# A change to a kernel

A Trainium2 kernel in raw Bass. Each change is traced through the code before it is run; then its result is given, and at the end why.

## The inputs

From the reference program:

~~~python
D_MODEL = 1024
BATCH = 1
SEQ = 256
DEPTH = 1
DEC_BATCH = 1
DEC_SEQ = 1024
PAST_LEN = 256
GRID_W = 64
NA_HEADS = 8
NA_HEAD_DIM = D_MODEL // 16
NA_WIDTH = NA_HEADS * NA_HEAD_DIM
NA_KH = 8
NA_KW = 16
POOL_WINDOWS = (2, 4, 8, 16)
POOL_GROUPS = 4
POOL_WIDTH = D_MODEL // 4
POOL_GROUP_DIM = POOL_WIDTH // POOL_GROUPS
CONV_WIDTH = D_MODEL // 4
CONV_K = 31
N_BRANCH = 3
N_IN = 3 * NA_WIDTH + POOL_WIDTH + 2 * CONV_WIDTH + N_BRANCH * D_MODEL
FFN_HIDDEN = ((8 * D_MODEL + 3 * 256 - 1) // (3 * 256)) * 256
N_MOD = 6
EPS = 1e-6
NEG_INF = -1e30
kernel_name = "hybrid_na_pool_conv_prefix_dit_step"
_drawn_inputs = setup_inputs
def setup_inputs(seed: int = 0) -> dict:
    key = jax.random.key(seed)
    ks = jax.random.split(key, 32)
    def nrm(k, shape, scale):
        return scale * jax.random.normal(k, shape, jnp.float32)
    D = D_MODEL
    kv_shape = (DEC_BATCH, DEPTH, PAST_LEN, NA_HEADS, NA_HEAD_DIM)
    return {
        "x_prompt": nrm(ks[0], (BATCH, SEQ, D), 1.0),
        "x_sample": nrm(ks[1], (DEC_BATCH, DEC_SEQ, D), 1.0),
        "cache_k": nrm(ks[2], kv_shape, 1.0),
        "cache_v": nrm(ks[3], kv_shape, 1.0),
        "c": nrm(ks[4], (DEC_BATCH, D), 1.0),
        "c_ctx": nrm(ks[5], (D,), 1.0),
        "w_mod": nrm(ks[6], (DEPTH, D, N_MOD * D), 0.5 * D ** -0.5),
        "b_mod": nrm(ks[7], (DEPTH, N_MOD * D), 0.02),
        "norm1_g": 1.0 + nrm(ks[8], (DEPTH, D), 0.05),
        "norm2_g": 1.0 + nrm(ks[9], (DEPTH, D), 0.05),
        "w_in": nrm(ks[10], (DEPTH, D, N_IN), D ** -0.5),
        "b_gate": nrm(ks[11], (DEPTH, N_BRANCH * D), 0.02),
        "rpb": nrm(ks[12], (DEPTH, NA_HEADS, 2 * NA_KH - 1, 2 * NA_KW - 1), 0.1),
        "w_oa": nrm(ks[13], (DEPTH, NA_WIDTH, D), NA_WIDTH ** -0.5),
        "w_pool": nrm(ks[14], (DEPTH, POOL_GROUPS, POOL_GROUP_DIM, POOL_GROUP_DIM), POOL_GROUP_DIM ** -0.5),
        "pool_scale": 1.0 + nrm(ks[15], (DEPTH, POOL_WIDTH), 0.05),
        "w_ob": nrm(ks[16], (DEPTH, POOL_WIDTH, D), POOL_WIDTH ** -0.5),
        "w_dw": nrm(ks[17], (DEPTH, CONV_K, CONV_WIDTH), CONV_K ** -0.5),
        "b_dw": nrm(ks[18], (DEPTH, CONV_WIDTH), 0.02),
        "conv_norm_g": 1.0 + nrm(ks[19], (DEPTH, CONV_WIDTH), 0.05),
        "conv_norm_b": nrm(ks[20], (DEPTH, CONV_WIDTH), 0.02),
        "w_oc": nrm(ks[21], (DEPTH, CONV_WIDTH, D), CONV_WIDTH ** -0.5),
        "w_out": nrm(ks[22], (DEPTH, D, D), D ** -0.5),
        "w_gu": nrm(ks[23], (DEPTH, D, 2 * FFN_HIDDEN), D ** -0.5),
        "w_down": nrm(ks[24], (DEPTH, FFN_HIDDEN, D), FFN_HIDDEN ** -0.5),
        "final_g": 1.0 + nrm(ks[25], (D,), 0.05),
    }
def setup_inputs(seed=0):
    import zlib
    import numpy as np
    out = dict(_drawn_inputs(seed))
    spreads = {}
    factors = {'cache_k': 6.071,
     'cache_v': 5.044,
     'norm2_g': 3.706,
     'b_gate': 8.0,
     'rpb': 64.0,
     'pool_scale': 7.856,
     'b_dw': 8.0,
     'conv_norm_g': 8.0,
     'conv_norm_b': 33.991}
    for name, (base, spread) in spreads.items():
        noise = np.random.default_rng([zlib.crc32(name.encode()), seed]).standard_normal(out[name].shape)
        drawn = base * np.exp(spread * noise) if base else spread * noise
        out[name] = __import__('jax').numpy.asarray(drawn.astype(out[name].dtype))
    for name, factor in factors.items():
        out[name] = (out[name] * factor).astype(out[name].dtype)
    return out
~~~

## The kernel

This version passes the check below. Parts that the changes do not touch are left out, as marked.

~~~python
import collections
from contextlib import ExitStack
import numpy as np
import concourse.bass as bass
from concourse import mybir
F32 = mybir.dt.float32
FR = mybir.dt.float32r
ACT = mybir.ActivationFunctionType
ALU = mybir.AluOpType
AX = mybir.AxisListType.X
P = 128
D = 1024
KD = D // P
LAT, CTX, PAST = 1024, 256, 256
T = LAT + CTX
NT = T // P
CHUNKS = ((0, 512), (512, LAT), (LAT, T))
HEADS, DH = 8, 64
NAW = HEADS * DH
# ... lines 20 to 44 left out
WROWS, WCOLS = 12, 32
COL0 = (0, 8, 24, 32)
KIND = (0, 1, 1, 2)
KINDS = 3
SPAN = WCOLS + TCOLS
WINDOWS = len(COL0) * ROWS * WCOLS // P
V_CTX, V_PAST = WINDOWS, WINDOWS + CTX // P
V_BLOCKS = V_PAST + PAST // P
# ... lines 53 to 63 left out
class Pipe:
    def __init__(self, g, ctx):
        nc = g.nc
        sb = lambda name, shape, dt=F32: ctx.enter_context(nc.sbuf_tensor(name, shape, dt))
        sem = lambda name: ctx.enter_context(nc.semaphore(name))
# ... lines 69 to 105 left out
        mm = nc.tensor.matmul(out, w, a[:, k, cols[0]:cols[1]], start=(first and part == 0), stop=(last and part == 2))
# ... lines 107 to 113 left out
def front_engines(g, W, held):
    nc = g.nc
    with ExitStack() as ctx:
        signals = []
        def sem(name):
            signals.append(held.enter_context(nc.semaphore(name)))
            return signals[-1]
        sb = lambda name, shape, dt=F32: ctx.enter_context(nc.sbuf_tensor(name, shape, dt))
# ... lines 122 to 152 left out
        cached_kT = sb("cached_kT", [P, 4, PAST])
# ... lines 154 to 185 left out
        STEPS = 2 * KD
        modp = g.aux[:, 1, 0:2 * 3 * KD]
        banks = g.ps_all[:, 0:2, :]
        ctx_banks = (0, 1, 6, 7)
        RB = (g.ps_all[:, 2, :], g.ps_all[:, 3, :], g.ps_all[:, 5, 0:CTX])
        RB_TILES = ((0, 4), (4, 8), (8, 10))
        rows = g.ps_all[:, 4:8, :].rearrange("p b n -> p (b n)")
        mod_cols = g.ps_all[:, 4, 0:8 * KD]
        SPLIT = (3, 5)
        PAIRS = [(c, f) for c in range(3) for f in range(KD)]
        flip = g.ps_all[:, 4:6, :]
# ... lines 197 to 211 left out
        def sync(sp):
# ... lines 213 to 221 left out
            def load_mod(n):
                if n >= 2:
                    sp.wait_ge(acc_step, STEPS * (n - 1))
# ... lines 225 to 237 left out
            def store_tokens(u):
# ... lines 239 to 244 left out
                for n, kc in enumerate(COL0):
                    for parity in range(2):
                        sp.dma_start(v_windows[n, parity, :, :, col:col + P], vt[parity * GW + kc:parity * GW + kc + WCOLS, 0:LAT // P, :]).then_inc(tok_stored, 16)
# ... lines 248 to 281 left out
            for u in range(MIX):
# ... lines 283 to 291 left out
                if u == 2:
                    sp.wait_ge(ck_out, 2)
                    sp.dma_start(g.d["kT"][:, :, T:T + PAST].rearrange("a p t -> p a t"), cached_kT[:, :, :]).then_inc(ck_stored, 16)
# ... lines 295 to 326 left out
        def tensor(pe):
            def bank(n):
                if n >= RING:
                    pe.wait_ge(*after(n - RING))
                return g.ps_all[:, n % RING, :]
# ... lines 332 to 351 left out
            def modulation(n):
                pe.wait_ge(acc_step, STEPS * (n + 1))
# ... lines 354 to 414 left out
            def turn_ctx(t):
                pe.wait_ge(x_in[len(X_GROUPS) - 1], 16)
                for h in range(2):
# ... lines 418 to 424 left out
                    for f in range(4):
                        mm = nc.tensor.transpose(g.ps_all[:, ctx_banks[m], f * P:(f + 1) * P], x_ctx[:, t, (4 * h + f) * P:(4 * h + f + 1) * P], g.ident[:, :])
# ... lines 427 to 516 left out
        def scalar(act):
# ... lines 518 to 524 left out
            def evacuate(u, c):
                n = JOB["unit", u, c]
                a, b = CHUNKS[c]
                ps = g.ps_all[:, n % RING, :]
# ... lines 529 to 564 left out
            def upper(n):
# ... lines 566 to 569 left out
                else:
# ... lines 571 to 574 left out
                    for p, q, j in token_pieces(a, b):
                        last = nc.scalar.activation(normed[:, n % 3, p - a:q - a], xn[:, f, p:q], ACT.Identity,
                                                    bias=g.mod[:, f, j:j + 1], scale=g.gain[:, 0, f, j:j + 1])
# ... lines 578 to 587 left out
            def square_tile(t):
# ... lines 589 to 591 left out
                nc.scalar.activation(normed[:, :, :].rearrange("p b n -> p (b n)")[:, 0:D], src, ACT.Square,
                                     accum_out=tok[:, 0, t:t + 1]).then_inc(sq_done, 1)
# ... lines 594 to 604 left out
            def root(c):
# ... lines 606 to 609 left out
                nc.scalar.activation(tok[:, 1, a:b], tok[:, 0, a:b], ACT.Sqrt, bias=g.eps[:, 0:1], scale=1.0 / D).then_inc(root_ready, 1)
# ... lines 611 to 617 left out
            def ctx_columns(t):
                for h in range(2):
                    m = 2 * t + h
                    act.wait_ge(ctx_turned, m + 1)
                    nc.scalar.activation(XT[:, 4 * h:4 * h + 4, LAT + t * P:LAT + (t + 1) * P], g.ps_all[:, ctx_banks[m], :].rearrange("p (f n) -> p f n", n=P),
# ... lines 623 to 650 left out
            for u in range(MIX):
# ... lines 652 to 670 left out
                if u == U_VAR:
                    for c in range(3):
# ... lines 673 to 675 left out
                        nc.scalar.activation(sig[:, a:b], g.ps_all[:, n % RING, 0:b - a], ACT.Sqrt, bias=g.eps[:, 0:1], scale=1.0 / CW).then_inc(a_free, 1)
                if u == U_POOL:
                    for t in range(2):
                        for c in range(3):
# ... lines 680 to 682 left out
                            nc.scalar.activation(ppad[:, t, a:b], g.ps_all[:, n % RING, 0:b - a], ACT.Copy,
                                                 scale=g.cols[:, OFF["pool_scale"] + t:OFF["pool_scale"] + t + 1]).then_inc(a_free, 1)
                    split(u + 2)
                if u == 15:
                    for t in range(2):
                        act.wait_ge(ln_step, 1 + 2 * (t + 1))
                        for n, at in ((LAT, 0), (CTX, CCTX)):
                            x = conv[:, t, at:at + n]
                            nc.scalar.activation(x, x, ACT.Silu, bias=g.cols[:, OFF["cn_b"] + t:OFF["cn_b"] + t + 1],
# ... lines 692 to 694 left out
        def vector(dve):
# ... lines 696 to 699 left out
            def modulation(n):
# ... lines 701 to 704 left out
                for k in range(KD):
                    for j in range(2):
# ... lines 707 to 709 left out
                        else:
                            dve.wait_ge(acc_step, STEPS * n + 2 * k + j - 1)
                            nc.vector.scalar_tensor_tensor(acc, w, c, acc, ALU.mult, ALU.add).then_inc(acc_step, 1)
            def glu_out(t, c):
# ... lines 714 to 716 left out
                for _, c0, w, tok in [p for p in PIECES if p[0] == c]:
                    at = padded(tok, HALF, HALF + LAT + HALF)
                    last = nc.vector.tensor_tensor(glu[:, t, at:at + w], g.ps_all[:, n % RING, c0:c0 + w], sig[:, tok:tok + w], ALU.mult)
# ... lines 720 to 749 left out
            def centre():
                for c in range(3):
                    n = JOB["mean", 0, c]
                    dve.wait_ge(done, n + 1)
                    for t in range(2):
                        for _, c0, w, tok in [p for p in PIECES if p[0] == c]:
                            at = padded(tok, 0, CCTX)
                            last = nc.vector.scalar_tensor_tensor(conv[:, t, at:at + w], g.ps_all[:, n % RING, c0:c0 + w], -1.0 / CW, conv[:, t, at:at + w], ALU.mult, ALU.add)
# ... lines 758 to 905 left out
QT = NT
LOCAL = WROWS * WCOLS
PCOLS = LOCAL + PAST
HALVES = ((0, LAT // 2), (LAT // 2, T))
HALF_TILES = (4, QT)
def tile_plan(n):
    return divmod(n, len(COL0)) if n < LAT // P else None
def window_start(row):
    return min(max(row - KH // 2, 0), ROWS - KH)
def blocks(n):
    plan = tile_plan(n)
    if plan is None:
        return [], [(3, V_CTX), (4, V_CTX + 1)]
    half, group = plan
    return [(j, len(COL0) * group + half + j) for j in range(3)], [(3, V_PAST), (4, V_PAST + 1)]
def turned_at(j):
    return j * P if j < 3 else 512 + (j - 3) * P
GATES = 3 * KD
BESIDE = 21
TURN, TIMES = 2, 3
STEPS = HEADS * QT
STEPS_END = STEPS + TIMES
UNIT_PIECES = 3 * KD
LEAD = 2 * UNIT_PIECES
def pieces_before(s):
    return LEAD + (BESIDE * UNIT_PIECES - LEAD) * s // STEPS_END
def chunk_step(q):
    n = KD * (q + 1)
    if n <= LEAD:
        return -1
    return next(s for s in range(STEPS_END) if pieces_before(s + 1) >= n)
class Gates:
    def __init__(self, g, ctx, W):
        sem = lambda name: ctx.enter_context(g.nc.semaphore(name))
        self.W = W
        self.staged = ctx.enter_context(g.nc.sbuf_tensor("gate_rows", [P, 2, CHUNKS[0][1]], F32))
        self.done, self.free, self.stored = sem("gate_done"), sem("gate_free"), (sem("gate_stored0"), sem("gate_stored1"))
        self.rows = g.nc.dram_tensor("gates", (GATES, P, T), F32, kind="Internal").ap()
def attention_engines(g, G, sem, front):
    nc = g.nc
    W, staged = G.W, G.staged
    g_done, g_free, g_stored = G.done, G.free, G.stored
    with ExitStack() as ctx:
        sb = lambda name, shape, dt=F32: ctx.enter_context(nc.sbuf_tensor(name, shape, dt))
        KW_ = T + PAST
        kq_src = sb("kq_src", [P, KW_])
        bias_src = sb("bias_src", [P, 2, WROWS, SPAN])
        QS = sb("QS", [P, 2, T], FR)
        KA = sb("KA", [P, 2, KW_], FR)
        KB = sb("KB", [P, 2, KW_], FR)
        VV = sb("VV", [P, 2, V_BLOCKS, 2 * DH], FR)
        bias = sb("bias", [P, 2, KINDS, LOCAL])
        col_mask = sb("col_mask", [P, KINDS, WCOLS])
        prob = sb("prob", [P, 3, PCOLS])
        PT = sb("PT", [P, 2, 5, 2 * P], FR)
        OT = sb("OT", [P, T])
        OLO = sb("OLO", [64, HALVES[1][1] - HALVES[1][0]])
        st = sb("softmax_cols", [P, 4, 6])
        psG = g.ps_all[:, 0:2, :]
        psS_local, psS_past = g.ps_all[:, 3, 0:LOCAL], g.ps_all[:, 4, 0:PAST]
        psT = g.ps_all[:, 5:7, :].rearrange("p b n -> p (b n)")
        psV = (g.ps_all[:, 2, :], g.ps_all[:, 7, :])
        q_in, k_in, v_in, mask_in = sem("q_in"), sem("k_in"), sem("v_in"), sem("mask_in")
        b_in, b_cleared = (sem("b_in0"), sem("b_in1")), sem("b_cleared")
# ... lines 970 to 977 stand in the diff
        NL = LAT // P
        def b0(s):
            return (s // QT) * NL + min(s % QT, NL)
        def tables_ready(h, half):
            return table_ready, KINDS * (2 * h + half + 1)
        def chunks_ending(s):
            return [q for q in range(3 * BESIDE) if chunk_step(q) == s]
        def units_freed(s):
            return [q // 3 for q in chunks_ending(s) if q % 3 == 2]
        def by_tiles(tiles, tokens):
            return [(tiles[:, n * 2 * P:(n + 1) * 2 * P].rearrange("p (r c) -> p r c", c=TCOLS),
                     tokens[:, 0:LAT].rearrange("p (r c) -> p r c", c=GW)[:, :, n * TCOLS:(n + 1) * TCOLS]) for n in range(len(COL0))] + [
                        (tiles[:, LAT:T], tokens[:, LAT:T])]
        q_rows = g.d["qT"].rearrange("a p t -> (a p) t")
        k_rows = g.d["kT"].rearrange("a p t -> (a p) t")
        out_rows = g.d["branch"].rearrange("a p t -> (a p) t")
        wv = g.d["w_in"].rearrange("(k p) n -> p k n", p=P)
        def sync(sp):
            def load_w(u):
                sp.wait_ge(W.lo_ready, MIX + u)
                col = GATE_COL + (u % 3) * D + (u // 3) * P
                sp.dma_start(W.raw[:, :].rearrange("p (k n) -> p k n", n=P), wv[:, :, col:col + P]).then_inc(W.raw_in, 48)
            def load_k(h):
                if h:
                    sp.wait_ge(v_lo, h)
                for half in range(2):
                    sp.dma_start(kq_src[half * 64:half * 64 + 64, :], k_rows[h * 64:h * 64 + 64, :]).then_inc(k_in, 16)
            def load_q(h):
                sp.wait_ge(k_lo, h + 1)
                for half in range(2):
                    sp.dma_start(kq_src[half * 64:half * 64 + 64, 0:T], q_rows[h * 64:h * 64 + 64, :]).then_inc(q_in, 16)
            def load_b(h, half):
                if h:
                    sp.wait_ge(*tables_ready(h - 1, half))
                else:
                    sp.wait_ge(b_cleared, half + 1)
                for r in range(TROWS):
                    row = TROWS * half + r
                    first = window_start(row)
                    at = first - half * KH // 2
                    sp.dma_start(bias_src[r * TCOLS:(r + 1) * TCOLS, half, at:at + KH, :], rpb_rows(g, h, first - row + KH - 1)).then_inc(b_in[half], 16)
            def load_v(h):
                sp.wait_ge(q_lo, h + 1)
                col = slice(h * DH, (h + 1) * DH)
                for at, src in ((0, g.v_windows), (V_CTX, g.d["v"][LAT:T, :]), (V_PAST, g.d["cache_v"])):
                    part = src[:, col].rearrange("(t p) n -> p t n", p=P)
                    sp.dma_start(v_src[:, at:at + part.shape[1], :], part).then_inc(v_in, 16)
            def store_gate(q):
                u, c = q // 3, q % 3
                a, b = CHUNKS[c]
                sp.wait_ge(g_free, q + 1)
# ... lines 1029 to 1034 left out
            for group, kind in ((0, 0), (1, 1), (3, 2)):
                sp.dma_start(col_mask[:, kind, :], mask_rows(g, group)).then_inc(mask_in, 16)
# ... lines 1037 to 1046 left out
            for s in range(STEPS_END + 1):
                for q in chunks_ending(s - 1):
                    if q >= 4:
                        store_gate(q)
                if s == 0:
                    load_w(3)
                h, n = s // QT, s % QT
                if h + 1 < HEADS:
                    if s == 1 or (n == 0 and h):
                        load_k(h + 1)
                    if n in (1, 4):
                        load_b(h + 1, n // 4)
                    elif n == 3:
                        load_q(h + 1)
                    elif n == 6:
                        load_v(h + 1)
                if n == 9 and h < HEADS:
                    store_out(h, 0)
                if n == TIMES + 1 and h > 0:
                    store_out(h - 1, 1)
                for u in units_freed(s - 3):
                    if 0 < u <= BESIDE - 2:
                        load_w(u + 3)
            store_out(HEADS - 1, 1)
            sp.wait_ge(out_stored, 16 * 2 * HEADS)
            for b in range(2):
                sp.wait_ge(g_stored[b], 16 * ((3 * BESIDE + 1 - b) // 2))
        def tensor(pe):
            def gate_piece(x):
                q, k = x // KD, x % KD
                u, c = q // 3, q % 3
                a, b = CHUNKS[c]
                if k == 0:
                    if c == 0:
                        pe.wait_ge(W.lo_ready, MIX + u + 1)
                    if q >= 2:
                        pe.wait_ge(g_free, q - 1)
                    else:
                        pe.wait_ge(*front.after([n for n in range(len(JOBS)) if n % RING == q][-1]))
                w = slice(k * P, (k + 1) * P)
                mm = products(nc, psG[:, q % 2, 0:b - a], W.hi[:, u % 2, w], W.lo[:, u % 2, w], g.AH, g.AL, k, (a, b), k == 0, k == KD - 1)
                if k == KD - 1:
                    mm.then_inc(g_done, 1)
            def scores(s):
                b, n = s // QT % 2, s % QT
# ... lines 1092 to 1108 stand in the diff
            def turn(s):
                pe.wait_ge(normal, s + 1)
                for bank, bl in enumerate(blocks(s % QT)):
                    if bl:
                        pe.wait_ge(p_lo[bank], b0(s) if bank == 0 else s)
                        for j, _ in bl:
                            mm = nc.tensor.transpose(psT[:, turned_at(j):turned_at(j) + P], prob[:, s % 3, j * P:(j + 1) * P], g.ident[:, :])
                        mm.then_inc(t_done[bank], 1)
            def value(s):
                b, n = s // QT % 2, s % QT
                if n == 0:
                    pe.wait_ge(v_lo, s // QT + 1)
                if n < NL:
                    pe.wait_ge(p_lo[0], b0(s) + 1)
                pe.wait_ge(p_lo[1], s + 1)
                if s >= 2:
                    pe.wait_ge(summed_v, s - 1)
                both = sum(blocks(n), [])
                for m, (j, v) in enumerate(both):
                    mm = nc.tensor.matmul(psV[s % 2][:, 0:2 * P], VV[:, b, v, :], PT[:, s % 2, j, :], start=(m == 0), stop=(m == len(both) - 1))
                mm.then_inc(times_v, 1)
            for x in range(LEAD):
                gate_piece(x)
            for s in range(STEPS_END):
                x0, x1 = pieces_before(s), pieces_before(s + 1)
                if s < STEPS:
                    scores(s)
                for x in range(x0, (x0 + x1) // 2):
                    gate_piece(x)
                if 0 <= s - TURN < STEPS:
                    turn(s - TURN)
                for x in range((x0 + x1) // 2, x1):
                    gate_piece(x)
                if 0 <= s - TIMES < STEPS:
                    value(s - TIMES)
        def scalar(act):
            def split(u):
                act.wait_ge(W.raw_in, 48 * (MIX + u + 1))
                if u >= 2:
                    act.wait_ge(g_done, 3 * (u - 1))
                nc.scalar.activation(W.hi[:, u % 2, :], W.raw[:, :], ACT.Copy).then_inc(W.hi_ready, 1)
            def prepare(what, h):
                b = h % 2
                if what == "k":
                    act.wait_ge(k_in, h * 32 + 32)
                    nc.scalar.activation(KA[:, b, :], kq_src[:, :], ACT.Copy).then_inc(k_hi, 1)
                elif what == "q":
                    act.wait_ge(q_in, h * 32 + 32)
                    for out, src in by_tiles(QS[:, b, :], kq_src):
                        nc.scalar.activation(out, src, ACT.Copy, scale=DH ** -0.5).then_inc(q_hi, 1)
                elif what == "v":
                    act.wait_ge(v_in, h * 48 + 48)
                    nc.scalar.activation(VV[:, b, :, 0:DH], v_src, ACT.Copy).then_inc(v_hi, 1)
            def gate_out(q):
                u, c = q // 3, q % 3
                n = CHUNKS[c][1] - CHUNKS[c][0]
                act.wait_ge(g_done, q + 1)
                if q >= 2:
                    act.wait_ge(g_stored[q % 2], 16 * (q // 2))
                col = OFF["b_gate"] + (u % 3) * KD + u // 3
                nc.scalar.activation(staged[:, q % 2, 0:n], psG[:, q % 2, 0:n], ACT.Identity, bias=g.cols[:, col:col + 1]).then_inc(g_free, 1)
            def exponential(s):
                plan = tile_plan(s % QT)
# ... lines 1172 to 1180 stand in the diff
                for bank, bl in enumerate(blocks(s % QT)):
                    if bl:
                        act.wait_ge(t_done[bank], (b0(s) if bank == 0 else s) + 1)
                        j0, j1 = bl[0][0], bl[-1][0] + 1
                        nc.scalar.activation(PT[:, s % 2, j0:j1, 0:P], psT[:, turned_at(j0):turned_at(j0) + (j1 - j0) * P].rearrange("p (j n) -> p j n", n=P), ACT.Copy).then_inc(p_hi[bank], 1)
            def lower_rows(h, half):
                act.wait_ge(summed_v, h * QT + HALF_TILES[half])
                if 2 * h + half:
                    act.wait_ge(out_ready, 2 * h + half)
                a, b = HALVES[half]
                nc.scalar.activation(OLO[:, 0:b - a], OT[64:P, a:b], ACT.Copy).then_inc(olo_ready, 1)
            split(1)
            act.wait_ge(*front.ends[1])
            for q in range(2):
                gate_out(q)
            prepare("k", 0)
            gate_out(2)
            split(2)
            prepare("q", 0)
            nc.scalar.activation(st[:, 3, 3:4], g.eps[:, 0:1], ACT.Exp).then_inc(table_loaded, 1)
            for s in range(STEPS_END + 1):
                h, n = s // QT, s % QT
                for q in chunks_ending(s - 1):
                    if q >= 3:
                        gate_out(q)
                if s == 3:
                    act.wait_ge(table_loaded, 1)
                if s < STEPS:
                    exponential(s)
                if s == 0:
                    prepare("v", 0)
                if 0 <= s - TURN < STEPS:
                    upper(s - TURN)
                for u in units_freed(s - 1):
                    if 0 < u <= BESIDE - 2:
                        split(u + 2)
                if h + 1 < HEADS:
                    if n == (2 if h else 3):
                        prepare("k", h + 1)
                    elif n == 5:
                        prepare("q", h + 1)
                    elif n == 8:
                        prepare("v", h + 1)
                if n == 9 and h < HEADS:
                    lower_rows(h, 0)
                if n == TIMES + 1 and h > 0:
                    lower_rows(h - 1, 1)
            lower_rows(HEADS - 1, 1)
        def vector(dve):
            def prepare(h):
                b = h % 2
                r = 64 if b == 0 else 0
                parts = by_tiles(QS[r:r + 64, b, :], kq_src[r:r + 64, :])
                for n, (part, src) in enumerate(parts):
                    dve.wait_ge(q_hi, h * len(parts) + n + 1)
                    op = nc.vector.scalar_tensor_tensor(part, src, DH ** -0.5, part.bitcast(F32), ALU.mult, ALU.subtract)
                op.then_inc(q_lo, 1)
            def maximum(s):
                b, n = s // QT % 2, s % QT
                plan = tile_plan(n)
                dve.wait_ge(scored, s + 1)
                if s >= 3:
                    dve.wait_ge(t_done[1], s - 2)
                c = st[:, s % 4, :]
                if not plan:
                    nc.vector.tensor_reduce(c[:, 2:3], psS_past, AX, ALU.max, negate=True).then_inc(max_ready, 1)
                    return
                half, group = plan
                if group == 0:
                    dve.wait_ge(*tables_ready(s // QT, half))
                nc.vector.tensor_reduce(c[:, 1:2], psS_past, AX, ALU.max).then_inc(max_step, 1)
                nc.vector.tensor_tensor_reduce(prob[:, s % 3, 0:LOCAL], psS_local, bias[:, half, KIND[group], :],
                                               1.0, -3.0e38, ALU.add, ALU.max, c[:, 0:1]).then_inc(max_step, 1)
                dve.wait_ge(max_step, 2 * (b0(s) + 1))
# ... lines 1255 to 1262 stand in the diff
            def lower(s):
                for bank, bl in enumerate(blocks(s % QT)):
                    if bl:
                        dve.wait_ge(p_hi[bank], (b0(s) if bank == 0 else s) + 1)
                        j0, j1 = bl[0][0], bl[-1][0] + 1
                        nc.vector.tensor_tensor(PT[:, s % 2, j0:j1, P:2 * P], psT[:, turned_at(j0):turned_at(j0) + (j1 - j0) * P].rearrange("p (j n) -> p j n", n=P),
                                                PT[:, s % 2, j0:j1, 0:P].bitcast(F32), ALU.subtract).then_inc(p_lo[bank], 1)
            def gather(s):
                h, n = s // QT, s % QT
                dve.wait_ge(times_v, s + 1)
                if h and n in (0, HALF_TILES[0]):
                    dve.wait_ge(out_stored, 16 * (2 * (h - 1) + (n > 0) + 1))
                plan = tile_plan(n)
                if plan:
                    half, group = plan
                    out = OT[:, half * LAT // 2:(half + 1) * LAT // 2].rearrange("p (r w c) -> p w r c", r=TROWS, c=TCOLS)[:, group, :, :]
                    both = psV[s % 2][:, 0:2 * P].rearrange("p (a r c) -> p r c a", a=2, c=TCOLS)
                else:
                    out, both = OT[:, n * P:(n + 1) * P], psV[s % 2][:, 0:2 * P].rearrange("p (a q) -> p q a", a=2)
                nc.vector.tensor_reduce(out, both, AX, ALU.add).then_inc(summed_v, 1)
            def add_rows(h, half):
                a, b = HALVES[half]
                rows = OT[0:64, a:b]
                dve.wait_ge(olo_ready, 2 * h + half + 1)
                nc.vector.tensor_tensor(rows, rows, OLO[:, 0:b - a], ALU.add).then_inc(out_ready, 1)
            prepare(0)
            for s in range(STEPS_END + 1):
                h, n = s // QT, s % QT
                if s < STEPS:
                    maximum(s)
                if 0 <= s - 1 < STEPS:
                    total(s - 1)
                if 0 <= s - TIMES - 1 < STEPS:
                    gather(s - TIMES - 1)
                if 0 <= s - TURN < STEPS:
                    lower(s - TURN)
                if n == 5 and h + 1 < HEADS:
                    prepare(h + 1)
                if n == 9 and h < HEADS:
                    add_rows(h, 0)
                if n == TIMES + 1 and h > 0:
                    add_rows(h - 1, 1)
            add_rows(HEADS - 1, 1)
        def gpsimd(pool):
# ... lines 1307 to 1311 left out
                if what == "k":
                    pool.wait_ge(k_hi, h + 1)
                    nc.gpsimd.tensor_tensor(KB[:, b, :], kq_src[:, :], KA[:, b, :].bitcast(F32), ALU.subtract).then_inc(k_lo, 1)
                elif what == "v":
                    pool.wait_ge(v_hi, h + 1)
                    nc.gpsimd.tensor_tensor(VV[:, b, :, DH:2 * DH], v_src, VV[:, b, :, 0:DH].bitcast(F32), ALU.subtract).then_inc(v_lo, 1)
            def tables(h, half):
                pool.wait_ge(b_in[half], 16 * TROWS * (h + 1))
                if h:
                    pool.wait_ge(max_step, 2 * (b0((h - 1) * QT + 4 * half + 3) + 1))
                for kind in range(KINDS):
                    seen = bias_src[:, half, :, TCOLS // 2 * kind:TCOLS // 2 * kind + WCOLS]
                    nc.gpsimd.tensor_tensor(bias[:, half, kind, :].rearrange("p (i j) -> p i j", j=WCOLS), seen[:, :, ::-1],
                                            col_mask[:, kind, :].rearrange("p (a j) -> p a j", a=1).broadcast_to([P, WROWS, WCOLS]), ALU.add).then_inc(table_ready, 1)
            def normalise(s):
                a = 0 if tile_plan(s % QT) else LOCAL
                pool.wait_ge(sum_ready, s + 1)
                c, pr = st[:, s % 4, :], prob[:, s % 3, :]
                nc.gpsimd.tensor_scalar(pr[:, a:PCOLS], pr[:, a:PCOLS], c[:, 5:6], 1.0, ALU.mult, ALU.mult).then_inc(normal, 1)
            lower(1)
            pool.wait_ge(mask_in, 16 * KINDS)
            for half in range(2):
                nc.gpsimd.memset(bias_src[:, half, :, :], NEG).then_inc(b_cleared, 1)
            prepare("k", 0)
            tables(0, 0)
            lower(2)
            tables(0, 1)
            for s in range(STEPS_END):
                h, n = s // QT, s % QT
                if 0 <= s - 1 < STEPS:
                    normalise(s - 1)
                if s == 1:
                    prepare("v", 0)
                if s == QT:
                    clear(g, front.signals)
                for u in units_freed(s - 1):
                    if 0 < u <= BESIDE - 2:
                        lower(u + 2)
                if n == 1 and 0 < h < HEADS:
                    tables(h, 1)
                if h + 1 < HEADS:
                    if n == (2 if h else 3):
                        prepare("k", h + 1)
                    elif n == 4:
                        tables(h + 1, 0)
# ... lines 1357 to 1363 stand in the diff
    return bass.AP(tensor=mask.tensor, offset=mask.offset + group * TCOLS * GW + COL0[group], ap=[[0, TROWS], [GW, TCOLS], [1, WCOLS]])
def rpb_rows(g, h, first):
    rpb = g.d["rpb"]
    rows, width = 2 * KH - 1, 2 * GW - 1
    return bass.AP(tensor=rpb.tensor, offset=rpb.offset + (h * rows + first) * width + WCOLS,
                   ap=[[1, TCOLS], [width, KH], [1, SPAN]])
RCH = ((0, 512), (512, LAT), (LAT, T))
FIRST_PASS, SECOND_PASS = (0, 2), (1,)
WIDE = 512
UNITS_WO = GATES + KD
UNITS_FFN = UNITS_WO + KD
HTILES = HID // P
PROJ = (("w_oc", 0, (6, 7), 2), ("w_ob", 2, (4, 5), 1), ("w_oa", 4, (0, 1, 2, 3), 0))
STAGED = (6, 7, 4, 5, 0, 1, 2, 3)
NORM = [(c, f) for c in FIRST_PASS + SECOND_PASS for f in range(KD)]
R_RING = 8
FFN = [(side, h) for h in range(2) for side in ("a", "b")]
FFN_AT = {unit: UNITS_FFN + n for n, unit in enumerate(FFN)}
UNITS_DOWN = UNITS_FFN + len(FFN)
def up_order(h):
    return (1, 0, 2) if h else (0, 2, 1)
FIRST_HIDDEN = [(h, c) for h in range(2) for c in up_order(h)]
def rear_jobs():
    jobs = [("gate", u, c) for u in range(BESIDE, GATES) for c in range(3)]
    jobs += [("proj", i, c, j) for i in range(KD) for c in range(3) for j in range(3)]
    jobs += [("wo", m, c) for m in range(KD) for c in FIRST_PASS]
    for m in range(KD):
        jobs.append(("wo", m, 1))
        jobs += [("stat", 0)] if m == 1 else [("rb", 0), ("rb", 2)] if m == 2 else []
    jobs += [("a", 0, 0), ("stat", 1), ("a", 0, 2), ("rb", 1), ("b", 0, 0), ("b", 0, 2), ("a", 0, 1), ("b", 0, 1)]
    return jobs + [(side, 1, c) for side in ("a", "b") for c in up_order(1)]
REAR = rear_jobs()
REAR_AT = {job: n for n, job in enumerate(REAR)}
CONSUMER = {"gate": "act", "rb": "rb", "a": "act", "stat": "stat"}
WINOGRAD = BLOCKS - 1
PAIRS_FFN = 2 * WINOGRAD
SLOT_RING = 10
SLOTS_OF = {"P1": (0,), "P2": (1,), "P6": (4,), "P5": (5,), "P7": (6,), "P4": (3,), "P3": (7,), "X0": (0, 1), "X1": (2, 3)}
PRODUCT_RING = 7
MOD_BANK = 7
PLACE = ((0, 0), (1, 0), (0, 1), (1, 1), (0, 0), (1, 1), (0, 1), (1, 0))
SUM_STEP = {4: 3, 5: 1, 6: 2, 7: 4}
def product_order():
    order = [(0, "P1")]
    for p in range(PAIRS_FFN):
        order += [(p, name) for name in (("P2", "P6", "X0") if p else ("P2", "X0", "P6")) + ("P5", "P7", "X1")]
# ... lines 1410 to 1441 left out
READ = {"P2": 0, "P6": 4, "P5": 8, "P3": 12}
# ... lines 1443 to 1467 left out
def token_tiles(group):
    chunks = FIRST_PASS if group == 0 else SECOND_PASS
# ... lines 1470 to 1474 left out
def rear_engines(g, G, sem, attention):
    nc = g.nc
    W, g_stored = G.W, G.stored
    with ExitStack() as ctx:
# ... lines 1479 to 1485 left out
        X = [at("X0", [P, KD, WIDE], 0), at("X1", [P, KD, WIDE], 16384), at("X2", [P, KD, CTX], 32768)]
# ... lines 1487 to 1557 left out
        Q0, Q1 = 3 * BESIDE, 3 * GATES
        MERGED = 3 * KD
        STEPS = 2 * KD
# ... lines 1561 to 1570 left out
        def bank_of(job):
            return g.ps_all[:, REAR_AT[job] % R_RING, :]
# ... lines 1573 to 1615 left out
        def down_bank(name, m):
            if name == "ctx":
                return g.ps_all[:, 4 + m // 2, (m % 2) * CTX:(m % 2 + 1) * CTX]
            return g.ps_all[:, 4 * (ROUND[name] % 2) + m, :]
        def final_bank(job):
            return g.ps_all[:, FINAL_AT[job] % FINAL_RING, :]
# ... lines 1622 to 1682 left out
        def sync(sp):
            def load_w(u):
# ... lines 1685 to 1689 left out
                elif u < UNITS_WO:
                    m = u - GATES
                    for name, k0, tiles, _ in PROJ:
                        src = g.d[name].rearrange("(k p) n -> p k n", p=P)[:, :, m * P:(m + 1) * P]
                        sp.dma_start(W.raw[:, k0 * P:(k0 + len(tiles)) * P].rearrange("p (k n) -> p k n", n=P), src).then_inc(W.raw_in, 16)
# ... lines 1695 to 1701 left out
            def load_down(n):
# ... lines 1703 to 1705 left out
                if n == 0:
                    sp.wait_ge(W.lo_ready, MIX + UNITS_DOWN)
                    sp.wait_ge(acc_step, STEPS * KD)
# ... lines 1709 to 1744 left out
            def load_gates(q):
# ... lines 1746 to 1751 left out
                if i * 3 + 2 >= BESIDE:
# ... lines 1753 to 1791 left out
            def load_gate2(n):
                if n:
                    sp.wait_ge(acc_step, STEPS * n)
# ... lines 1795 to 1832 left out
            load_w(BESIDE + 2)
# ... lines 1834 to 1842 left out
            for q in range(Q0 + 3, Q1):
                store_gate(q)
                if q % 3 == 2:
                    load_w(GATES + q // 3 - BESIDE)
# ... lines 1847 to 1930 left out
        def tensor(pe):
# ... lines 1932 to 1950 left out
            def project(i, c, j):
                a, b = RCH[c]
                _, k0, tiles, _ = PROJ[j]
# ... lines 1954 to 1957 left out
                for n, k in enumerate(tiles):
                    w = slice((k0 + n) * P, (k0 + n + 1) * P)
# ... lines 1960 to 1975 left out
            def stat(group):
                pe.wait_ge(squared, 2 * KD if group == 0 else 3 * KD)
                pe.wait_ge(added, 2 * (KD - 1) if group == 0 else 3 * (KD - 1))
                token_sums(("stat", group), sumsq, last_square, token_tiles(group))
# ... lines 1980 to 2001 left out
            def quarter_product(p, name):
                out = g.ps_all[:, product_bank(p, name), :]
# ... lines 2004 to 2018 left out
                else:
                    hi, lo = slot(8 * p + SLOTS_OF[name][0])
                    ah, al, k0, a = operands[name]
                    for k in range(4):
                        w = slice(k * P, (k + 1) * P)
                        mm = products(nc, out, hi[:, w], lo[:, w], ah, al, k0 + k, (a, a + WIDE), k == 0, k == 3)
                mm.then_inc(prod_done, 1)
            def gate2_products(n):
                if n == 0:
                    pe.wait_ge(*released(last_ring_job(MOD_BANK)))
                pe.wait_ge(acc_step, STEPS * (n + 1))
                for j in range(2):
                    mm = nc.tensor.matmul(g.ps_all[:, MOD_BANK, 2 * n + j:2 * n + j + 1], gate2_acc[:, j, :], g.ones[:, 0:1], start=True, stop=True)
# ... lines 2032 to 2043 left out
            def down_group(n):
# ... lines 2045 to 2049 left out
                for m in range(KD if name == "ctx" else 4):
                    if k == 0:
                        down_bank_wait(name, m)
                    if name == "ctx":
                        if k == 0 and m % 2 == 0:
                            pe.wait_ge(zeros_ready, 1)
                            nc.tensor.matmul(g.ps_all[:, 4 + m // 2, :], zeros[:, 0:P], zeros[:, :], start=True, stop=False)
# ... lines 2057 to 2101 left out
            for u in range(BESIDE, GATES):
# ... lines 2103 to 2152 left out
        def scalar(act):
            def split(u):
                act.wait_ge(W.raw_in, 48 * (MIX + u + 1))
                if u >= BESIDE + 2:
# ... lines 2157 to 2161 left out
            def gate_out(q):
# ... lines 2163 to 2168 left out
                nc.scalar.activation(staged[:, q % 2, 0:n], bank_of(job)[:, 0:n], ACT.Identity, bias=g.cols[:, col:col + 1]).then_inc(a_free, 1)
# ... lines 2170 to 2189 left out
            def roots(job, first, count):
                act.wait_ge(*finished(job))
                nc.scalar.activation(tok[:, 0, first:first + count], bank_of(job)[:, 0:count], ACT.Sqrt, bias=g.eps[:, 0:1], scale=1.0 / D).then_inc(s_free, 1)
            def final_roots(c):
# ... lines 2194 to 2196 left out
                nc.scalar.activation(tok[:, 0, first:first + count], final_bank(job)[:, 0:count], ACT.Sqrt, bias=g.eps[:, 0:1], scale=1.0 / D).then_inc(fs_free, 1)
            def normed_upper(n):
                c, f = NORM[n]
                a, b = RCH[c]
                if c in SECOND_PASS:
# ... lines 2202 to 2205 left out
                    nc.scalar.activation(X[c][:, f, :], X[c][:, f, :], ACT.Identity, scale=g.gain[:, 1, f, 0:1], bias=g.mod[:, 3 * KD + f, 0:1]).then_inc(t_ready, 1)
# ... lines 2207 to 2253 left out
            def copy_product(p):
# ... lines 2255 to 2262 left out
                nc.scalar.activation(temp[TEMP["11"][side]][:, :], g.ps_all[:, product_bank(p, "P1"), :], ACT.Copy).then_inc(copied, 1)
            def gate_quarter(i, name):
                p = 2 * i
                x = temp[TEMP[name][0]][:, :]
                if name == "ctx":
# ... lines 2268 to 2270 left out
                    nc.scalar.activation(x, g.ps_all[:, product_bank(p, "X0"), :], ACT.Silu).then_inc(q_ready, 1)
# ... lines 2272 to 2301 left out
            def last_squares(t, half):
# ... lines 2303 to 2311 left out
                nc.scalar.activation(sq_last[:, :], final_bank(job), ACT.Square, accum_out=tok_last[:, half, t - LAT // P:t - LAT // P + 1]).then_inc(last_squared, 1)
            def last_roots():
                act.wait_ge(last_step, 1)
                nc.scalar.activation(tok_last[:, 2, :], tok_last[:, 2, :], ACT.Sqrt, bias=g.eps[:, 0:1], scale=1.0 / D).then_inc(last_root, 1)
# ... lines 2316 to 2328 left out
            split(BESIDE + 1)
            for n in range(KD):
                split_branch(n)
                if n == 2:
                    split(BESIDE + 2)
# ... lines 2334 to 2385 left out
            for p in range(PAIRS_FFN):
# ... lines 2387 to 2410 left out
                if p == KD:
                    act.wait_ge(gate2_done, KD)
                    nc.scalar.activation(g.mod[:, 5 * KD:6 * KD, :], g.ps_all[:, MOD_BANK, 0:2 * KD].rearrange("p (m j) -> p m j", j=2), ACT.Copy).then_inc(gate2_out, 1)
# ... lines 2414 to 2444 left out
        def gpsimd(pool):
# ... lines 2446 to 2465 left out
            for u in range(BESIDE + 1, GATES + 2):
# ... lines 2467 to 2492 left out
        def vector(dve):
# ... lines 2494 to 2515 left out
            def diagonals(group, first, count):
                dve.wait_ge(s_free, group + 1)
                nc.vector.reciprocal(tok[:, 1, first:first + count], tok[:, 0, first:first + count]).then_inc(rstd_ready, 1)
                dve.wait_ge(rstd_ready, group + 1)
# ... lines 2520 to 2585 left out
            def add(p, name):
# ... lines 2587 to 2602 left out
                nc.vector.tensor_tensor(temp[TEMP[out][side]][:, :], g.ps_all[:, product_bank(p, source), :], temp[TEMP[first][side]][:, :],
                                        ALU.add).then_inc(summed, 1)
            def hidden_quarter(i, name):
# ... lines 2606 to 2608 left out
                if name == "ctx":
                    dve.wait_ge(prod_done, PRODUCT_AT[p, "X1"] + 1)
                    src = g.ps_all[:, product_bank(p, "X0"), :]
# ... lines 2612 to 2615 left out
            def gate2(n):
# ... lines 2617 to 2619 left out
                for k in range(KD):
                    for j in range(2):
# ... lines 2622 to 2624 left out
                        else:
                            dve.wait_ge(acc_step, STEPS * n + 2 * k + j - 1)
# ... lines 2627 to 2816 left out
            for n in range(FIRST_LOWER, len(DOWN)):
# ... lines 2818 to 2824 left out
                elif name == "P2":
# ... lines 2826 to 2831 left out
                    elif k == 6:
                        dve.wait_ge(gain_ready, KD)
                        nc.vector.tensor_reduce(gain_cols[:, :], gain_diag[:, :, :], AX, ALU.add).then_inc(gain_cols_ready, 1)
# ... lines 2835 to 2883 left out
def phase_middle(g):
    nc = g.nc
    g.operands_end = nc.sbuf_base
    with ExitStack() as ctx:
        sem = lambda name: ctx.enter_context(nc.semaphore(name))
# ... lines 2889 to 2891 left out
        with ExitStack() as held:
            front = front_engines(g, W, held)
            G = Gates(g, ctx, W)
# ... lines 2895 to 2924 left out
_SCRATCH = (("xT", (KD, P, T)), ("qT", (4, P, T)), ("kT", (4, P, T + PAST)), ("v", (T, NAW)),
            ("branch", (KD, P, T)), ("merged", (KD, P, T)))
def build(nc, arrays, phases=9, scratch_kind="Internal"):
# ... lines 2928 to 2934 left out
    with ExitStack() as ctx:
        sb = lambda name, shape, dt=F32: ctx.enter_context(nc.sbuf_tensor(name, shape, dt))
# ... lines 2937 to 2945 left out
        g.ps_all = ctx.enter_context(nc.psum_tensor("ps_all", [P, 8, 512], F32))
        g.ps = g.ps_all[:, 0:6, :].rearrange("p (s c) n -> p s c n", s=2)
        g.aux = g.ps_all[:, 6:8, :]
# ... lines 2949 to 2953 left out
def lay_out(i):
    both = np.stack([columns(i["c"][0]), columns(i["c_ctx"])], axis=2).reshape(P, 2 * KD)
# ... lines 2956 to 2958 left out
    rpb = np.zeros((HEADS, 2 * KH - 1, 2 * GW - 1), np.float32)
# ... lines 2960 to 2972 left out
    a = {
# ... lines 2974 to 2980 left out
        "cache_k": np.asarray(i["cache_k"][0, 0]).reshape(PAST, NAW), "cache_v": np.asarray(i["cache_v"][0, 0]).reshape(PAST, NAW),
# ... lines 2982 to 2985 left out
def kernel(**inputs):
# ... lines 2987 to 2992 left out
    shape = (1, 1, CTX, HEADS, DH)
    return (r["y_prompt_dram"].reshape(1, CTX, D), r["y_sample_dram"].reshape(1, LAT, D),
            r["new_k_dram"].reshape(shape), r["new_v_dram"].reshape(shape))
~~~

## The check

Each version is built for the chip and then run in the instruction-level simulator with its race detector on. The run must end, and the outputs must be finite and agree with the reference within bounds. A version can fail by a data race, a semaphore race, a deadlock, NaN or inf, wrong values, a read of memory that it has not written, or a refusal by the build. The simulator fills memory that was never written with NaN and refuses most reads of bytes that still belong to an earlier tile. The race detector takes semaphore waits and drains, with what follows from them, as order. Queue order serves between TensorE's matmuls and transposes, except in the row-tile case below; on another engine it does not order a compute instruction's write after an earlier compute instruction's read, whatever the distance. It also counts as data races, when nothing orders them, two engines on one PSUM bank and 32-partition quadrant, reads included; two matmuls from different row tiles of one tiling mode into one bank and quadrant; and two Pool instructions in which different Q7 cores both read or both write the same 16 partitions, the cores being counted from each operand's start partition. A wait on an engine's compute instruction covers its earlier compute instructions. Most reads of SBUF or PSUM bytes last written under another tensor's name are refused, padding included.

## Change 1, to the kernel above

~~~diff
--- before.py
+++ after.py
@@ -970,8 +970,8 @@
         v_src = kq_src[:, 0:V_BLOCKS * DH].rearrange("p (t n) -> p t n", n=DH)
         q_hi, q_lo, k_hi, k_lo, v_hi, v_lo = sem("q_hi"), sem("q_lo"), sem("k_hi"), sem("k_lo"), sem("v_hi"), sem("v_lo")
         table_ready, table_loaded = sem("bias_ready"), sem("exp_table_loaded")
-        scored, max_step, max_ready, exp_ready, sum_step, sum_ready, normal = (
-            sem("scored"), sem("max_step"), sem("max_ready"), sem("exp_ready"), sem("sum_step"), sem("sum_ready"), sem("normalised"))
+        scored, max_step, max_ready, past_ready, local_ready, sum_step, sum_ready, normal = (
+            sem("scored"), sem("max_step"), sem("max_ready"), sem("past_exp_ready"), sem("local_exp_ready"), sem("sum_step"), sem("sum_ready"), sem("normalised"))
         t_done, p_hi, p_lo = (sem("t_done0"), sem("t_done1")), (sem("p_hi0"), sem("p_hi1")), (sem("p_lo0"), sem("p_lo1"))
         times_v, summed_v, olo_ready, out_ready, out_stored = (sem("times_v"), sem("summed_v"), sem("olo_ready"),
                                                                sem("out_ready"), sem("out_stored"))
@@ -1092,17 +1092,19 @@
                 if n == 0:
                     pe.wait_ge(q_lo, s // QT + 1)
                     pe.wait_ge(k_lo, s // QT + 1)
-                if s:
-                    pe.wait_ge(exp_ready, s)
                 plan = tile_plan(n)
                 at = 2 * plan[1] + plan[0] if plan else n
                 q = QS[:, b, at * P:(at + 1) * P]
                 if plan:
                     r0, c0 = plan[0] * KH // 2, COL0[plan[1]]
+                    if s:
+                        pe.wait_ge(max_step, 2 * b0(s))
                     for m, K in enumerate((KA, KB)):
                         keys = K[:, b, 0:LAT].rearrange("p (r c) -> p r c", c=GW)[:, r0:r0 + WROWS, c0:c0 + WCOLS]
                         nc.tensor.matmul(psS_local.rearrange("p (i j) -> p i j", j=WCOLS), q, keys, start=(m == 0), stop=(m == 1))
                 k0 = T if plan else LAT
+                if s:
+                    pe.wait_ge(past_ready, s)
                 for m, K in enumerate((KA, KB)):
                     mm = nc.tensor.matmul(psS_past, q, K[:, b, k0:k0 + PAST], start=(m == 0), stop=(m == 1))
                 mm.then_inc(scored, 1)
@@ -1172,9 +1174,9 @@
                 act.wait_ge(max_ready, s + 1)
                 c = st[:, s % 4, :]
                 pr = prob[:, s % 3, :]
+                nc.scalar.activation(pr[:, LOCAL:PCOLS], psS_past, ACT.Exp, bias=c[:, 2:3], accum_out=c[:, 4:5]).then_inc(past_ready, 1)
                 if plan:
-                    nc.scalar.activation(pr[:, 0:LOCAL], pr[:, 0:LOCAL], ACT.Exp, bias=c[:, 2:3], accum_out=c[:, 3:4])
-                nc.scalar.activation(pr[:, LOCAL:PCOLS], psS_past, ACT.Exp, bias=c[:, 2:3], accum_out=c[:, 4:5]).then_inc(exp_ready, 1)
+                    nc.scalar.activation(pr[:, 0:LOCAL], pr[:, 0:LOCAL], ACT.Exp, bias=c[:, 2:3], accum_out=c[:, 3:4]).then_inc(local_ready, 1)
             def upper(s):
                 if s >= 2:
                     act.wait_ge(times_v, s - 1)
@@ -1255,8 +1257,10 @@
                 nc.vector.tensor_scalar(c[:, 2:3], c[:, 0:1], c[:, 1:2], -1.0, ALU.max, ALU.mult).then_inc(max_ready, 1)
             def total(s):
                 c = st[:, s % 4, :]
-                dve.wait_ge(exp_ready, s + 1)
-                if tile_plan(s % QT):
+                if not tile_plan(s % QT):
+                    dve.wait_ge(past_ready, s + 1)
+                else:
+                    dve.wait_ge(local_ready, b0(s) + 1)
                     nc.vector.tensor_tensor(c[:, 4:5], c[:, 3:4], c[:, 4:5], ALU.add).then_inc(sum_step, 1)
                     dve.wait_ge(sum_step, b0(s) + 1)
                 nc.vector.reciprocal(c[:, 5:6], c[:, 4:5]).then_inc(sum_ready, 1)
@@ -1357,7 +1361,7 @@
                     elif n == 8:
                         prepare("v", h + 1)
         return Engines(sync, tensor, scalar, vector, gpsimd,
-                       [(g_free, 3 * BESIDE), (g_free, 3 * BESIDE - 1), (summed_v, STEPS)] + [(exp_ready, STEPS)] * 2
+                       [(g_free, 3 * BESIDE), (g_free, 3 * BESIDE - 1), (summed_v, STEPS)] + [(max_step, 2 * HEADS * NL), (past_ready, STEPS)]
                        + [(p_lo[0], HEADS * NL), (p_lo[1], STEPS), (summed_v, STEPS)])
 def mask_rows(g, group):
     mask = g.d["col_mask"]
~~~

### Trace

1. Hunks in order.
 - Semaphores: `exp_ready` becomes `past_ready` and `local_ready`, one more semaphore in all.
 - `scores`: the single wait `exp_ready >= s` goes. For plan tiles with s > 0, `max_step >= 2*b0(s)` now stands before the local matmuls (bank 3). For every s > 0, `past_ready >= s` stands before the past matmuls (bank 4).
 - `exponential`: the past Exp comes first and increments `past_ready`. The local Exp comes second and increments `local_ready`.
 - `total`: non-plan tiles wait on `past_ready >= s+1`, plan tiles on `local_ready >= b0(s)+1`.
 - Ends list: bank 3 ends at `(max_step, 2*HEADS*NL)`, bank 4 at `(past_ready, STEPS)`.

2. Counts. QT = 10, NL = 8, STEPS = 80. `tile_plan(n)` returns a tuple for n < 8, and (0, 0) is a non-empty tuple, so it is truthy. `b0(s) = (s // QT) * 8 + min(s % QT, 8)` is the number of plan tiles before s. Each plan tile adds 2 to `max_step`: the past `tensor_reduce` and the `tensor_tensor_reduce`. The later `tensor_scalar` increments `max_ready` only.
 - s=1: b0=1, PE waits for 2, reached by tile 0's `tensor_tensor_reduce`.
 - s=10: b0=8, waits for 16; tiles 8 and 9 add none.
 - s=77: b0=63, waits for 126.
 - Total: 64 plan tiles, 128 = 2*8*8.

3. Bank 3. Can the local matmuls of s overwrite scores that are still being read? The only reader of `psS_local` is `tensor_tensor_reduce(prob[:, s % 3, 0:LOCAL], psS_local, ...)`, as the local Exp reads `pr[:, 0:LOCAL]` in SBUF. The value 2*b0(s) is the second increment of the latest plan tile, so that read has finished. DVE's next read of bank 3 follows `scored >= s+1`, which rides on the last past matmul. A wait on that TensorE instruction covers the local ones before it. Matmul and reader cannot share bank 3.

4. Bank 4. It is read by DVE's maximum over `psS_past` and by ACT's past Exp. `past_ready >= s` means that the past Exp of s-1 is complete. ACT had waited `max_ready >= s`. In a plan tile `max_ready` comes from `tensor_scalar`, after `max_step >= 2*(b0+1)`; in a non-plan tile it comes from the reduce itself. Both reads therefore precede the new write. ACT begins its read only after DVE's read of the same step, so those two do not collide either. While PE writes bank 3 for s, ACT may still read bank 4 for s-1; the Trainium skill's page "PSUM — Partial Sum Buffer" allows different banks at the same time.

5. Can a wait be met by differing increments? `max_step` is incremented by DVE alone, `past_ready` and `local_ready` by ACT alone. At PE's wait for 2*b0(s), DVE cannot yet have added step s's increments, since they need `scored >= s+1`, which this same `scores(s)` produces. No ambiguity arises.

6. `total`. Plan tile s: `local_ready` has had b0(s)+1 increments once the local Exp of s is done. s=0 asks for 1, s=10 for 9, s=77 for 64. The sum reads c[3:4] and c[4:5]. Is c[4:5], written by the past Exp, ordered? That Exp now stands before the local one on ACT, and a wait on an engine's compute instruction covers its earlier compute instructions; the skill calls ScalarE's queue strict FIFO. Non-plan tiles read only c[4:5] after `past_ready >= s+1`; s=9 asks for 10, and ACT gives one per step. Closed by the check's covering rule.

7. Removed order: PE, and through `scored` DVE, may now run ahead of the local Exp of s-1. Which overwrites relied on it?
 - c[2:3] in slot s%4 is written by `maximum(s)`; the local Exp of s-4 read it. `scored >= s+1` carries `past_ready >= s`, the past Exp of s-1, which follows the local Exp of s-4 on ACT. Ordered.
 - c[0:1] and c[1:2], read by `tensor_scalar` of s-4: the chain through `max_ready >= s`, ACT, PE and `scored` orders the write after that read.
 - c[3:4] and c[4:5] are written by ACT at s, while DVE read slot s-4 in `total(s-4)`. That stands before `maximum(s)` in DVE's queue, and ACT waits `max_ready >= s+1`. Ordered.
 - prob slot s%3: `t_done[1] >= s-2` puts `turn(s-3)` first. That turn waited `normal`, hence `sum_ready`, hence both Exps of s-3. ACT's past Exp write at s follows `max_ready`, issued after that wait, in both tile kinds.

8. Does the local Exp of s-1 meet DVE's new write in prob? Slots (s-1)%3 and s%3 differ. Within one step the two Exps write columns 0:384 and 384:640, and accumulator columns 3 and 4; they share only reads. The bias c[2:3] is ready through `max_ready`. The initial write of `st[:, 3, 3:4]` is fenced by `table_loaded` before `exponential(3)`, still ahead of both Exps.

9. Pool. `normalise(s)` rewrites both parts of prob after `sum_ready >= s+1`. In a plan tile that rests on `local_ready`, covering the past Exp too; in a non-plan tile a = LOCAL and only the past part is touched. `tables` waits on `max_step` with its old numbers, which still count the bias reads. `clear(g, front.signals)` at s=10 follows `normalise(9)`: `sum_ready` 10, then `past_ready` 10, ACT, and `scored` 10, the same reach as before.

10. Deadlock? For s=1: PE needs `max_step` 2 and `past_ready` 1. DVE's `maximum(0)` needs `scored` 1, already issued, and ACT's past Exp needs `max_ready` 1. On DVE, `maximum(s)` stands before `total(s-1)` and depends on the past Exp of s-1, never on `total(s-1)`. At s=79, PE waits `past_ready` 79, given by step 78. Every edge points backward.

11. The rear. Bank 3's end of 128 is reached at s=77, the last plan tile, and its reads end there. Bank 4's end is 80. Could rear reuse of SBUF lean on the stronger old bank 3 end? PE passes `turn(79)` with `normal >= 80` and `value(79)` with `p_lo[1] >= 80` before its rear work, so PE is already behind every Exp. Rear lines of the other engines are partly left out, and any use of the ends there cannot be read.

12. Build. No printed line still names `exp_ready`. The operands of both activations are the old ones, only reordered. One more semaphore is allocated; the total in use cannot be formed from the printed lines, against the 256 on the core, of which some are reserved.

13. Weighing: no fault was found. The riskiest new access is PE's write of bank 3 while ACT is still in the exponentials of s-1; `pe.wait_ge(max_step, 2 * b0(s))` closes it, since bank 3 has no other reader. Next is the DVE sum reading c[4:5] on the strength of `local_ready`, closed by ACT order. What remains is the semaphore budget and the left-out lines. The forecast is a pass.

Verdict before the run: it passes the check (chance of passing: 93 in 100).

### Result

The version passed the check. It also gave the right result on a Trainium2 chip.

## Why change 1 passed

A near version failed with a data race:

~~~text
PsumBankConflict: PSUM bank conflict (core 0): DVE READ(ps_all) and the earlier PE WRITE(ps_all) both use PSUM bank 4, partitions 0-31, and nothing orders them: the earlier instruction is PE instruction #1732 and engine DVE is only synchronized with PE instructions through #1713.
Prior Instruction I-3669 :  PE Matmult out=[dt.float32@ps_all_set+2304:[[4096, 128], [1, 256]]] in=[dt.float32r@KB_set+1280:[[3072, 128], [1, 256]], dt.float32r@QS_set+256:[[2560, 128], [1, 128]]] start_tensor_calc=False stop_tensor_calc=True tile_size=(128, 128) tile_position=(0, 0)  update:S[scored]++1
[cut]
~~~

From that version to this one (the hunks that bear on the fault; 4 others are left out):

~~~diff
--- before.py
+++ after.py
@@ -963,8 +963,7 @@
         st = sb("softmax_cols", [P, 4, 6])
         psG = g.ps_all[:, 0:2, :]
-        psS_local = (g.ps_all[:, 3, 0:LOCAL], g.ps_all[:, 7, 0:LOCAL])
-        psS_past = (g.ps_all[:, 4, 0:PAST], g.ps_all[:, 4, PAST:2 * PAST])
+        psS_local, psS_past = g.ps_all[:, 3, 0:LOCAL], g.ps_all[:, 4, 0:PAST]
         psT = g.ps_all[:, 5:7, :].rearrange("p b n -> p (b n)")
-        psV = (g.ps_all[:, 2, 0:2 * P], g.ps_all[:, 2, 2 * P:4 * P])
+        psV = (g.ps_all[:, 2, :], g.ps_all[:, 7, :])
         q_in, k_in, v_in, mask_in = sem("q_in"), sem("k_in"), sem("v_in"), sem("mask_in")
         b_in, b_cleared = (sem("b_in0"), sem("b_in1")), sem("b_cleared")
@@ -1094,6 +1093,4 @@
                     pe.wait_ge(q_lo, s // QT + 1)
                     pe.wait_ge(k_lo, s // QT + 1)
-                if s >= 2:
-                    pe.wait_ge(exp_ready, s - 1)
                 plan = tile_plan(n)
                 at = 2 * plan[1] + plan[0] if plan else n
@@ -1101,10 +1098,14 @@
                 if plan:
                     r0, c0 = plan[0] * KH // 2, COL0[plan[1]]
+                    if s:
+                        pe.wait_ge(max_step, 2 * b0(s))
                     for m, K in enumerate((KA, KB)):
                         keys = K[:, b, 0:LAT].rearrange("p (r c) -> p r c", c=GW)[:, r0:r0 + WROWS, c0:c0 + WCOLS]
-                        nc.tensor.matmul(psS_local[s % 2].rearrange("p (i j) -> p i j", j=WCOLS), q, keys, start=(m == 0), stop=(m == 1))
+                        nc.tensor.matmul(psS_local.rearrange("p (i j) -> p i j", j=WCOLS), q, keys, start=(m == 0), stop=(m == 1))
                 k0 = T if plan else LAT
+                if s:
+                    pe.wait_ge(past_ready, s)
                 for m, K in enumerate((KA, KB)):
-                    mm = nc.tensor.matmul(psS_past[s % 2], q, K[:, b, k0:k0 + PAST], start=(m == 0), stop=(m == 1))
+                    mm = nc.tensor.matmul(psS_past, q, K[:, b, k0:k0 + PAST], start=(m == 0), stop=(m == 1))
                 mm.then_inc(scored, 1)
             def turn(s):
@@ -1245,11 +1246,11 @@
                 c = st[:, s % 4, :]
                 if not plan:
-                    nc.vector.tensor_reduce(c[:, 2:3], psS_past[s % 2], AX, ALU.max, negate=True).then_inc(max_ready, 1)
+                    nc.vector.tensor_reduce(c[:, 2:3], psS_past, AX, ALU.max, negate=True).then_inc(max_ready, 1)
                     return
                 half, group = plan
                 if group == 0:
                     dve.wait_ge(*tables_ready(s // QT, half))
-                nc.vector.tensor_reduce(c[:, 1:2], psS_past[s % 2], AX, ALU.max).then_inc(max_step, 1)
-                nc.vector.tensor_tensor_reduce(prob[:, s % 3, 0:LOCAL], psS_local[s % 2], bias[:, half, KIND[group], :],
+                nc.vector.tensor_reduce(c[:, 1:2], psS_past, AX, ALU.max).then_inc(max_step, 1)
+                nc.vector.tensor_tensor_reduce(prob[:, s % 3, 0:LOCAL], psS_local, bias[:, half, KIND[group], :],
                                                1.0, -3.0e38, ALU.add, ALU.max, c[:, 0:1]).then_inc(max_step, 1)
                 dve.wait_ge(max_step, 2 * (b0(s) + 1))
~~~

The riskiest spot is bank 4. `scores(s)` rewrites `psS_past`, which DVE's `maximum(s-1)` and ACT's past Exp both read. `pe.wait_ge(past_ready, s)` holds the write back until the Exp of s-1 is complete. That Exp had waited `max_ready >= s`, so DVE's read is finished as well. Bank 3 has one reader, `tensor_tensor_reduce`, and `pe.wait_ge(max_step, 2 * b0(s))` stands behind it.

The near version shows what the wait prevents. It split bank 4 into `g.ps_all[:, 4, 0:PAST]` and `g.ps_all[:, 4, PAST:2 * PAST]` and waited only `pe.wait_ge(exp_ready, s - 1)`. PE could therefore score s while step s-1 was still being read. The named matmul writes at 2304 = 4*512 + 256, the second half, so its step is odd. The DVE read that conflicts is likely a `tensor_reduce` over the first half in the step before. The message says DVE is synchronized with PE only through #1713, while the write is #1732.

The columns are disjoint, yet the deciding rule, from the PSUM skill page and the message, is that two engines must be ordered per bank and quadrant, not per address.

The trace in hindsight. The forecast was right. Step 4 decided it, by chaining `past_ready`, `max_ready` and DVE's read of bank 4; step 3 did the same for bank 3. Recounted: 64 plan tiles give `max_step` 128; the waits are 2 at s=1, 16 at s=10 and 126 at s=77; `local_ready` is asked for 64 at s=77. Step 11 left the rear's use of the ends open and step 12 the semaphore total, both for left-out lines; the passing run and build settle them for this version.

To carry over. When a wait is split so that a matmul may start earlier, list every reader of each PSUM bank it writes and check that the new wait covers the last of them; disjoint columns of one bank and quadrant give no protection between two engines.
